# A change to a kernel

A Trainium2 kernel in raw Bass. Each change is traced through the code before it is run; then its result is given, and at the end why.

## The inputs

From the reference program:

~~~python
D_MODEL = 1024
BATCH = 1
SEQ = 512
DEPTH = 1
CHUNK = 64
MIX_WIDTH = D_MODEL
CONV_W = MIX_WIDTH // 2
LRU_W = MIX_WIDTH - CONV_W
N_CONV_HEADS = 8
N_LRU_HEADS = 8
CONV_HD = CONV_W // N_CONV_HEADS
LRU_HD = LRU_W // N_LRU_HEADS
SHORT_CONV_K = 3
LRU_CONV_K = 4
LRU_C = 8.0
N_IN = 3 * CONV_W + 2 * LRU_W
PEER_HEADS = 8
PEER_TOPK = 16
N_KEYS = 128
N_EXPERTS = N_KEYS * N_KEYS
PEER_DK = 128
PEER_DK_HALF = PEER_DK // 2
PEER_BLOCK = 128
EPS = 1e-6
Q_BLOCK = 128
A_HEADS = 8
A_HEAD_DIM = 64
A_WIDTH = A_HEADS * A_HEAD_DIM
B_HEADS = 8
B_Q_RANK = 256
B_KV_RANK = 128
B_NOPE = 64
B_ROPE = 32
B_V_DIM = 64
B_WIDTH = B_HEADS * B_V_DIM
ROPE_BASE = 10000.0
FFN_HIDDEN = 2816
NORM_EPS = 1e-6
NEG_INF = -1e30
IN_SIZES = (A_WIDTH, A_WIDTH, A_WIDTH, A_HEADS, B_Q_RANK, B_KV_RANK, B_ROPE, D_MODEL, D_MODEL)
IN_WIDTH = 3 * A_WIDTH + A_HEADS + B_Q_RANK + B_KV_RANK + B_ROPE + 2 * D_MODEL
_drawn_inputs = setup_inputs
def setup_inputs(seed=0):
    out = dict(first_inputs(seed))
    for name, value in second_inputs(seed + 1).items():
        if name != "x":
            out[name + "_2"] = value
    return out
def setup_inputs(seed=0):
    import zlib
    import numpy as np
    out = dict(_drawn_inputs(seed))
    spreads = {}
    factors = {'norm1_g': 4.772,
     'conv_b_b': 2.77,
     'b_r': 8.0,
     'b_i': 8.0,
     'gn_a': 8.0,
     'gn_b': 8.0,
     'norm2_g': 6.252,
     'norm_mix_g_2': 3.368,
     'q_a_norm_g_2': 8.0,
     'kv_a_norm_g_2': 8.0,
     'b_gate_2': 8.0,
     'norm_ffn_g_2': 6.956}
    for name, (base, spread) in spreads.items():
        noise = np.random.default_rng([zlib.crc32(name.encode()), seed]).standard_normal(out[name].shape)
        drawn = base * np.exp(spread * noise) if base else spread * noise
        out[name] = __import__('jax').numpy.asarray(drawn.astype(out[name].dtype))
    for name, factor in factors.items():
        out[name] = (out[name] * factor).astype(out[name].dtype)
    return out
~~~

## The kernel

This version passes the check below. Parts that the changes do not touch are left out, as marked.

~~~python
import math
from contextlib import ExitStack
import numpy as np
import concourse.bass as bass
from concourse import mybir
F32 = mybir.dt.float32
F32R = mybir.dt.float32r
I32 = mybir.dt.int32
U32 = mybir.dt.uint32
ALU = mybir.AluOpType
ACT = mybir.ActivationFunctionType
AX_X = mybir.AxisListType.X
P = 128
T = 512
D = 1024
KD = D // P
TB = T // P
# ... lines 18 to 21 left out
HEAD_DIM = 64
# ... lines 23 to 57 left out
HEAD_SUMS = 16
# ... lines 59 to 84 left out
class Signal:
    def __init__(self, sem, step, values, counting):
        self.sem, self.step, self.count, self.values, self.counting = sem, step, 0, values, counting
    def inc(self, key):
        self.count += self.step
        if self.counting:
            assert key not in self.values, key
            self.values[key] = self.count
        assert self.values[key] == self.count, key
        return self.sem, self.step
# ... lines 95 to 98 left out
    def also(self, key, of):
        self.values[key] = self.values[of]
    def now(self):
        return self.sem, self.count
class Banks:
# ... lines 104 to 109 left out
        self.at, self.before, self.owner, self.taken = {}, {}, {}, {}
    def take(self, key, among):
        tensor, numbers = min(among, key=lambda choice: max(self.taken.get(n, -1) for n in choice[1]))
        self.before[key] = [self.owner[n] for n in numbers if n in self.owner]
        for n in numbers:
            self.owner[n], self.taken[n] = key, len(self.at)
        self.at[key] = tensor
        return tensor
# ... lines 118 to 145 left out
HALVES = (slice(0, T // 2), slice(T // 2, T))
# ... lines 147 to 154 left out
def build(nc, a, out_cols, values, counting):
    with ExitStack() as ctx:
        def sb(name, shape, dt=F32, scope=ctx):
            return scope.enter_context(nc.sbuf_tensor(name, shape, dt))
# ... lines 159 to 197 left out
        banks = Banks([ctx.enter_context(nc.psum_tensor(f"bank{i}", [P, T], F32)) for i in range(N_BANKS - 4)], bank_pairs)
# ... lines 199 to 201 left out
        scope = ExitStack()
        x = sb("residual", [P, KD, T], F32, scope)
        scope.close()
        scope = ExitStack()
# ... lines 206 to 208 left out
        scope = ExitStack()
# ... lines 210 to 217 left out
        square = sb("square", [P, 2, T])
        scaled = sb("scaled", [P, 2, T])
        rms = sb("rms", [P, 96])
# ... lines 221 to 228 left out
        scope = ExitStack()
        c_act = sb("c_act", [P, D], F32, scope)
        y = sb("y", [P, 8, T], F32, scope)
        ada_raw = [sb(f"ada_raw{i}", [P, D], F32, scope)[:] for i in range(RING)] \
            + [y[:, 2 * i:2 * i + 2, :].rearrange("p k t -> p (k t)") for i in range(RING)]
        ada_scratch = sb("ada_scratch", [P, D], F32, scope)
# ... lines 235 to 243 left out
        conv_pad = sb("conv_pad", [P, 2, T + 2], F32, scope)
        gate_c = sb("gate_c", [P, 2, T], F32, scope)
        a_square = sb("a_square", [P, T], F32, scope)
# ... lines 247 to 253 stand in the diff
        c_column = rms[:, 80:88]
        y_hi = [h_hi[:, c, :] for c in range(4)] + [lru_hi[:, c, :] for c in range(4)]
        y_lo = [h_lo[:, c, :] for c in range(4)] + [lru_lo[:, c, :] for c in range(4)]
        scope.close()
        scope = ExitStack()
# ... lines 259 to 271 left out
        sums16 = sb("sums", [P, 4, TOPK, TOPK], F32, route)
# ... lines 273 to 287 left out
        place_at = square[:, 0, 0:SCATTERED * HEADS * TOPK].rearrange("p (b c) -> p b c", b=SCATTERED).bitcast(U32)
        share = square[:, 1, 0:SCATTERED * HEADS * TOPK].rearrange("p (b c) -> p b c", b=SCATTERED)
        q_tile = scaled
# ... lines 291 to 299 left out
        c_late = sb("c_late", [P, D], F32, scope)
# ... lines 301 to 319 left out
        scope = ExitStack()
# ... lines 321 to 326 left out
        scope = ExitStack()
# ... lines 328 to 330 left out
        scope = ExitStack()
# ... lines 332 to 334 left out
        scope = ExitStack()
# ... lines 336 to 341 left out
        scope = ExitStack()
# ... lines 343 to 378 left out
        scope = ExitStack()
# ... lines 380 to 384 left out
        def const(name):
            lo, hi = CONST_AT[name]
            return consts[:, lo:hi]
        def col(name, i=0):
            c = COLUMN_AT[name] + i
            return columns[:, c:c + 1]
# ... lines 391 to 394 left out
        def temporary(k):
            return ((scaled, square)[k // 2 % 2])[:, k % 2, :]
# ... lines 397 to 469 left out
        def tensor():
            M = nc.tensor
            def take(key, among=banks.tensors):
                bank = banks.take(key, among)
                for before in banks.before[key]:
                    for done in (act, dve):
                        if before in done:
                            M.wait_ge(*done[before])
                return bank
# ... lines 479 to 495 left out
            def product(key, n, m_hi, m_lo, ready=None, order=range(KD), at=0, width=T, among=banks.tensors):
                bank = take(key, among)
                tiles = [(at + k * P, k) for k in order]
                partial(key, bank, n, m_hi, m_lo, tiles, True, True, ready, width).then_inc(*pe.inc(key))
# ... lines 500 to 503 left out
            def sums(key, tiles, at, groups=False, blocks=range(TB)):
                n = 2 if groups else 1
                picked = const("head_pick") if groups else const("ones")[:, 0:1]
                for tb in blocks:
                    for i, tile in enumerate(tiles):
                        ins = M.matmul(stat_bank[:, at + n * tb:at + n * tb + n], tile[:, tb * P:tb * P + P], picked,
                                       start=i == 0, stop=i == len(tiles) - 1)
                ins.then_inc(*pe.inc(key))
            def spread(key, at, expanded_values=None, blocks=range(TB)):
                bank = take(key)
                for tb in blocks:
                    r = rms[:, at + tb:at + tb + 1].broadcast_to([P, P]) if expanded_values is None \
                        else expanded_values[:, tb * P:tb * P + P]
                    ins = M.matmul(bank[:, tb * P:tb * P + P], r, const("ident"), start=True, stop=True)
                ins.then_inc(*pe.inc(key))
# ... lines 519 to 530 left out
            def shift_columns(half):
                M.wait_ge(*act["ada_row", half])
                for q in range(4):
                    at = ROWS_AT + 4 * half + q
                    ins = M.matmul(stat_bank[:, at:at + 1], ada_row[0:1, half, q * P:(q + 1) * P], const("ones")[0:1, 0:1],
# ... lines 536 to 540 left out
            sums("x_sum", [x_parts[0]], 0)
            row = [take(("ada_row", half)) for half in range(2)]
# ... lines 543 to 545 left out
            spread("x_spread", 0)
            shift_row(0, rows[2:4], row[0])
            pe.also(("ada_row", 0), ("ada", rows[3]))
# ... lines 549 to 551 left out
            pe.also(("ada_row", 1), ("ada", rows[7]))
            shift_columns(1)
            ready = h_ready("h1")
            together = [take(("in", i)) for i in range(TOGETHER)]
# ... lines 556 to 572 left out
            for c in range(4):
                M.wait_ge(*dve["xc", c])
                for g in range(2):
                    bank = take(("gate", c, g))
                    M.matmul(bank[:], gate_w[:, g, c, :], xc[:, c, :], start=True, stop=True).then_inc(*pe.inc(("gate", c, g)))
            for i in range(8, 17):
# ... lines 579 to 598 stand in the diff
            def out_tiles(tiles):
                for k, bank in enumerate(out_banks):
                    ins = partial(("out", k), bank, BLOCK_AT["w_out", k], y_hi, y_lo, [(c * P, c) for c in tiles],
# ... lines 602 to 613 stand in the diff
            def third(bank, w, k, m, t, start=False, stop=False):
                return M.matmul(bank[:, HALVES[t]], w[:, k * P:(k + 1) * P], m[:, HALVES[t]], start=start, stop=stop)
            def last_out_high(t):
                for i, k in enumerate([4, 5, 6, 7, 0, 1, 2, 3]):
                    third(last_banks[t], w_hi[last_out % SPLIT], k, y_lo[k], t, start=i == 0)
                    third(last_banks[t], w_hi[last_out % SPLIT], k, y_hi[k], t)
            def last_out_low(t):
                for k in [4, 5, 6, 7, 0, 1, 2, 3]:
# ... lines 622 to 629 stand in the diff
            M.wait_ge(*lo_done(last_out))
# ... lines 631 to 644 stand in the diff
            for t in range(2):
                for k in range(KD):
                    M.wait_ge(*act["h2_hi", t, k])
                    M.wait_ge(*dve["h2_lo", t, k])
                    for h, n in enumerate(first_q):
# ... lines 650 to 652 left out
                        third(q_banks[h], w_hi[n % SPLIT], k, h_lo_tiles[k], t, start=k == 0)
                        third(q_banks[h], w_hi[n % SPLIT], k, h_hi_tiles[k], t)
                        ins = third(q_banks[h], w_lo[n % SPLIT], k, h_hi_tiles[k], t, stop=k == KD - 1)
# ... lines 656 to 664 stand in the diff
                if h:
                    M.wait_ge(*act["q", h - 1])
                    if h == 1:
                        M.wait_ge(*keys_landed["keys"])
                    for c in range(2):
                        bank = take(("score", h - 1, c))
# ... lines 671 to 678 left out
            def own_tokens():
                for c in range(2):
                    bank = take(("own_x", c), single_banks)
                    for k in range(4):
                        for part in (h_hi, h_lo):
                            ins = M.matmul(bank[:, k * P:(k + 1) * P], part[:, 4 * c + k, DT:T].bitcast(F32), const("ident"),
                                           start=part is h_hi, stop=part is h_lo)
                    ins.then_inc(*pe.inc(("own_x", c)))
            def turn_chosen(tb):
                bank = take(("turn", tb), single_banks)
                M.wait_ge(*dve["routed", tb])
                for n in range(3):
                    ins = M.transpose(bank[:, n * P:(n + 1) * P], chosen[:, n, :], const("ident"))
                ins.then_inc(*pe.inc(("turn", tb)))
            def place(tb, quad):
                M.wait_ge(*act["hot_weight", tb, quad])
                tokens, weights = hot[quad % N_HOT][:, 0], hot_weight[quad % N_HOT]
                pair = take(("place", tb, quad), banks.pairs)
# ... lines 697 to 700 left out
                pe.also(("place", (tb, quad)), ("place", tb, quad))
# ... lines 702 to 856 left out
            def att_values(head_no):
# ... lines 858 to 864 left out
                for kb in range(TB):
                    blocks = slice(4 * kb, 3 * kb + TB)
# ... lines 867 to 912 left out
            for f in range(FFN_TILES):
                product(("ffn_gate", f), BLOCK_AT["w_ffn_gate", f], h_hi_tiles, h_lo_tiles, h_ready("h4") if f == 0 else None)
                if f == 0:
# ... lines 916 to 918 left out
                    sums("x3_sum", [scaled[:, 0, :], square[:, 1, :]], 0)
                product(("ffn_up", f), BLOCK_AT["w_ffn_up", f], h_hi_tiles, h_lo_tiles)
                if f == 0:
                    M.wait_ge(*dve["x3_rstd"])
                    spread("ffn_scale", 0)
            for m in range(KD - 1):
                bank = take(("down", m))
# ... lines 926 to 932 left out
            down_banks = [take(("down", KD - 1, t)) for t in range(2)]
# ... lines 934 to 946 left out
                if c == 2:
                    ins.then_inc(*pe.inc(("down", KD - 1, t)))
            for c in range(3):
# ... lines 950 to 969 stand in the diff
            def split_hi(limit):
                while split[0] < min(limit, len(PLAN)):
# ... lines 972 to 976 left out
                    S.activation(w_hi[n % SPLIT][:, 0:w], w_raw[n % RAW][:, 0:w], ACT.Copy).then_inc(*hi_done.inc(n))
                    split[0] += 1
            def load_sqrt(name):
                S.activation(rms[0:1, 95:96], col("eps")[0:1], ACT.Sqrt).then_inc(*act.inc(name + "_table"))
            def square_half(name, t):
                S.wait_ge(*dve[name, KD - 1, t])
                S.activation(square[:, 1, HALVES[t]], x[:, KD - 1, HALVES[t]], ACT.Square) \
# ... lines 984 to 990 stand in the diff
            def row_copy(half):
                S.wait_ge(*pe["ada_row", half])
                S.activation(ada_row[0:1, half, :], banks["ada_row", half][0:1, :], ACT.Copy).then_inc(*act.inc(("ada_row", half)))
            def h1_high(k):
                S.wait_ge(*dve["shift1", k // 4])
                S.wait_ge(*dve["h1_scaled", k])
                S.activation(h_hi[:, k, :], temporary(k), ACT.Identity, bias=ada[:, k:k + 1]).then_inc(*act.inc(("h1_hi", k)))
# ... lines 998 to 1006 left out
            root("x_root", 0, TB, D)
# ... lines 1008 to 1020 left out
            for c in range(4):
# ... lines 1022 to 1025 left out
                S.activation(padded[:, c % 2, 3:T + 3], banks["in", 2 * c][:], ACT.Copy).then_inc(*act.inc(("in", 2 * c)))
# ... lines 1027 to 1029 left out
            for c in range(4):
                for g, (dst, bias) in enumerate(((r_gate, "b_r"), (i_gate, "b_i"))):
                    S.wait_ge(*pe["gate", c, g])
                    S.activation(dst[:, c, :], banks["gate", c, g][:], ACT.Sigmoid, bias=col(bias, c)) \
                        .then_inc(*act.inc(("gate", c, g)))
            def gate_copy(c):
# ... lines 1036 to 1040 left out
                S.activation(gate_c[:, c % 2, :], banks["in", n][:], ACT.Copy).then_inc(*act.inc(("in", n)))
# ... lines 1042 to 1044 left out
            for c in range(4):
                S.activation(u_fac[:, c, :], r_gate[:, c, :], ACT.Tanh, scale=decay[:, c:c + 1]).then_inc(*act.inc(("tanh", c)))
                S.wait_ge(*act["tanh", c])
                S.activation(r_gate[:, c, :], r_gate[:, c, :], ACT.Exp, scale=minus_decay[:, c:c + 1]) \
# ... lines 1049 to 1051 left out
            for c in range(4):
                S.wait_ge(*dve["u_square", c])
                S.activation(u_fac[:, c, :], u_fac[:, c, :], ACT.Sqrt).then_inc(*act.inc(("u_root", c)))
            gate_copy(2)
            split_hi(14 + 2 + 3)
            def head_squares(tiles):
                for c in tiles:
                    S.wait_ge(*dve["y", c])
                    if c in (6, 7):
                        S.wait_ge(*pe["head_sum", c - 2])
                    if c in (0, 1):
                        S.wait_ge(*(pool if c else dve)["y_lo", 6 + c])
                    if c == 2:
                        S.wait_ge(*pe["head_sum", 0])
# ... lines 1066 to 1105 stand in the diff
                    S.wait_ge(*pool[name + "_added", k - 2])
                S.activation(scaled[:, 0, :] if k == 0 else square[:, k % 2, :], x[:, k, :], ACT.Square) \
                    .then_inc(*act.inc((name + "_square", k)))
# ... lines 1109 to 1123 left out
            def h2_high(t, k):
                S.wait_ge(*dve["h2_scaled", t, k])
                S.activation(h_hi[:, k, HALVES[t]], temporary(k)[:, HALVES[t]], ACT.Identity, bias=ada[:, 24 + k:25 + k]) \
# ... lines 1127 to 1137 left out
            for h in range(HEADS + 1):
                if h < HEADS:
# ... lines 1140 to 1145 left out
                    S.activation(q_tile[:, h % 2, :], banks["q", h][:], ACT.Copy).then_inc(*act.inc(("q", h)))
                    if h == 2:
                        S.activation(c_late[:], c_act[:], ACT.Copy).then_inc(*act.inc("c_late"))
                if h:
                    for c in range(2):
                        S.wait_ge(*pe["score", h - 1, c])
                        S.activation(scores[:, :, h - 1, c, :], banks["score", h - 1, c][:].rearrange("p (t n) -> p t n", t=TB),
                                     ACT.Copy).then_inc(*act.inc(("score", h - 1, c)))
# ... lines 1154 to 1166 left out
            def own_tokens():
                S.wait_ge(*dve["routed", 0])
                for c in range(2):
                    S.wait_ge(*pe["own_x", c])
                    S.activation(own[:, c * T:(c + 1) * T], banks["own_x", c][:], ACT.Copy).then_inc(*act.inc(("own_x", c)))
# ... lines 1172 to 1178 left out
            def turned(tb):
                S.wait_ge(*pe["turn", tb])
                S.activation(route_hi[tb % 2][:], banks["turn", tb][:, 2 * P:3 * P], ACT.Copy).then_inc(*act.inc(("route_hi", tb)))
                S.activation(chosen_t[tb % 2][:].rearrange("p n t -> p (n t)"), banks["turn", tb][:, 0:3 * P], ACT.Copy) \
                    .then_inc(*act.inc(("turn", tb)))
            def placed(tb, quad):
# ... lines 1185 to 1191 left out
                S.activation(placed_at(tb, quad), placed_part(tb, quad, 0), ACT.Copy).then_inc(*act.inc(("placed", tb, quad)))
# ... lines 1193 to 1217 left out
            def mix_hi(i, n):
# ... lines 1219 to 1227 left out
                S.activation(mixed[PAIR[g]][0][:, n, 0:DT], hidden[g % 2][:, n, :], ACT.Copy).then_inc(*act.inc(("mix_hi", g, n)))
            for i, g in enumerate(MIX_ORDER):
# ... lines 1230 to 1236 left out
                for k in range(KD):
# ... lines 1238 to 1245 left out
                    if i == len(MIX_ORDER) - 1:
# ... lines 1247 to 1251 left out
                        for s in range(2):
# ... lines 1253 to 1255 left out
                            S.activation(scaled[:, s, :] if first else square[:, s, :], x[:, k, :], ACT.Square,
                                         scale=col("final", k) if s else 1.0).then_inc(*act.inc(("x2_square", s, k)))
# ... lines 1258 to 1264 left out
            S.activation(r_new, r_new, ACT.Sqrt, bias=col("eps"), scale=1.0 / D).then_inc(*act.inc("x2_new"))
            split_hi(BLOCK_AT["w_latent2", 1] + 3)
            S.wait_ge(*pe["h_scale"])
            S.activation(h_scale[:], banks["h_scale"][:], ACT.Copy).then_inc(*act.inc("h_scale"))
            split_hi(BLOCK_AT["w_latent2", 2] + 3)
            for t in range(2):
                S.wait_ge(*dve["latent", t])
                S.activation(square[:, t, :], latent[:, t, :], ACT.Square).then_inc(*act.inc(("latent_square", t)))
            def hi_of_latent(n):
# ... lines 1274 to 1277 left out
                S.activation(latent_hi[n], temporary(n % 2), ACT.Identity, bias=0.0).then_inc(*act.inc(("latent_hi", n)))
            def copy(key, dst, src, wait, scale=1.0):
                S.wait_ge(*wait)
                S.activation(dst, src, ACT.Copy, scale=scale).then_inc(*act.inc(key))
            for n in range(8):
                split_hi(BLOCK_AT["w_qk2", n] + 3)
                if n == 0:
# ... lines 1285 to 1287 left out
                    S.activation(square[:, 0, :], latent[:, 2, :], ACT.Square).then_inc(*act.inc(("latent_square", 2)))
# ... lines 1289 to 1332 left out
            def gate_2(n):
                S.wait_ge(*dve["gates", n])
                S.activation(gate_tile(n), gate_tile(n), ACT.Tanh, bias=gate_bias[:, n:n + 1], scale=0.5).then_inc(*act.inc(("gate_2", n)))
# ... lines 1336 to 1407 left out
            for m2 in range(4):
                split_hi(BLOCK_AT["w_branch_b", m2] + 3)
                for n in range(2):
                    k = 2 * m2 + n
                    S.wait_ge(*dve["merged", k])
                    S.activation(merged_hi[:, k, :], merged[:, k, :], ACT.Copy, scale=0.5).then_inc(*act.inc(("merged_hi", k)))
            for k in range(KD):
                split_hi(BLOCK_AT["w_out2", k] + 3)
                S.wait_ge(*dve["x3", k])
                S.activation(h_hi[:, k, :], x[:, k, :], ACT.Copy, scale=col("norm_ffn", k)).then_inc(*act.inc(("h4_hi", k)))
                x_squares("x3", k)
            for f in range(FFN_TILES):
                split_hi(BLOCK_AT["w_ffn_gate", f] + 3)
                if f == 0:
# ... lines 1422 to 1425 left out
                    S.activation(ffn_scale[:], banks["ffn_scale"][:], ACT.Copy).then_inc(*act.inc("ffn_scale"))
# ... lines 1427 to 1431 left out
                S.activation(f_hi[:, f, :], s, ACT.Copy).then_inc(*act.inc(("f_hi", f)))
# ... lines 1433 to 1443 left out
        def vector():
# ... lines 1445 to 1456 left out
            def chain(ins, key=None):
                steps[0] += 1
                ins.then_inc(*dve.inc(key or ("step", steps[0])))
                V.wait_ge(*dve.now())
# ... lines 1461 to 1484 left out
            def rstd(root, key, at, n):
                V.wait_ge(*act[root])
                V.reciprocal(rms[:, at:at + n], rms[:, at:at + n]).then_inc(*dve.inc(key))
# ... lines 1488 to 1547 left out
            for c in range(4):
                V.wait_ge(*act["in", 2 * c])
                chain(V.tensor_scalar(xc[:, c, :], padded[:, c % 2, 0:T], col("conv_b", c), col("conv_bias", c), ALU.mult, ALU.add))
                for j in range(1, 4):
                    chain(V.scalar_tensor_tensor(xc[:, c, :], padded[:, c % 2, j:j + T], col("conv_b", 4 * j + c),
# ... lines 1553 to 1555 left out
            def conv_mult(c):
# ... lines 1557 to 1562 left out
                chain(V.tensor_scalar(y[:, c, :], conv_pad[:, c % 2, 0:T], col("conv_a", c), None, ALU.mult))
                for j in range(1, 3):
                    chain(V.scalar_tensor_tensor(y[:, c, :], conv_pad[:, c % 2, j:j + T], col("conv_a", 4 * j + c),
                                                 y[:, c, :], ALU.mult, ALU.add))
            def conv_gate(c):
                V.wait_ge(*pe["in", 10 + 3 * c])
                V.tensor_tensor(y[:, c, :], banks["in", 10 + 3 * c][:], y[:, c, :], ALU.mult).then_inc(*dve.inc(("in", 10 + 3 * c)))
                dve.also(("y", c), ("in", 10 + 3 * c))
# ... lines 1571 to 1573 left out
            def lru_factor(c):
# ... lines 1575 to 1577 left out
                chain(V.tensor_tensor(a_square[:], r_gate[:, c, :], r_gate[:, c, :], ALU.mult))
                V.scalar_tensor_tensor(u_fac[:, c, :], a_square[:], 1.0, u_fac[:, c, :], ALU.add, ALU.mult) \
# ... lines 1580 to 1595 left out
                lru_output(c)
            conv_mult(2)
            ada_tile(24)
# ... lines 1599 to 1640 stand in the diff
            def add_to_x(k, product, key, gate=None, done=None):
                V.wait_ge(*pe[done or product])
                if gate is None:
# ... lines 1644 to 1647 left out
                dve.also(key, product)
            def add_half(name, product, t, gate=1.0):
                V.wait_ge(*pe[product, KD - 1, t])
                V.scalar_tensor_tensor(x[:, KD - 1, HALVES[t]], banks[product, KD - 1, t][:, HALVES[t]], gate, x[:, KD - 1, HALVES[t]],
                                       ALU.mult, ALU.add).then_inc(*dve.inc((name, KD - 1, t)))
                dve.also((product, KD - 1, t), (name, KD - 1, t))
            for k in range(KD - 1):
                add_to_x(k, ("out", k), ("x1", k), ada[:, 16 + k:17 + k])
                ada_tile(33 + k)
                if k == KD - 2:
                    ada_columns(24, 32, 0.0, "shift2")
                    ada_columns(32, 40, 1.0, "scale2")
                    V.wait_ge(*dve["scale2"])
# ... lines 1661 to 1678 stand in the diff
            for t in range(2):
                for k in range(KD):
# ... lines 1681 to 1688 stand in the diff
                before = [None] * len(chains)
                for turn in zip(*chains):
                    for n, step in enumerate(turn):
# ... lines 1692 to 1704 left out
            def sums_of_two(h):
                s0, s1 = top_s[:, h:h + 2, 0, :], top_s[:, h:h + 2, 1, :]
                chain(V.tensor_tensor(pair_sums[:, :, 0:WIDE * TOPK].rearrange("p n (a b) -> p n a b", b=TOPK),
                                      s0[:, :, 0:WIDE].unsqueeze(3).broadcast_to([P, 2, WIDE, TOPK]),
                                      s1.unsqueeze(2).broadcast_to([P, 2, WIDE, TOPK]), ALU.add))
                chain(V.tensor_tensor(pair_sums[:, :, WIDE * TOPK:CANDIDATES].rearrange("p n (a b) -> p n a b", b=WIDE),
                                      s0[:, :, WIDE:TOPK].unsqueeze(3).broadcast_to([P, 2, TOPK - WIDE, WIDE]),
                                      s1[:, :, 0:WIDE].unsqueeze(2).broadcast_to([P, 2, TOPK - WIDE, WIDE]), ALU.add))
# ... lines 1713 to 1725 left out
            def route_tokens(tb):
# ... lines 1727 to 1735 left out
                chain(V.scalar_tensor_tensor(top_f[:].rearrange("p h c b -> p (h c) b"),
                                             const("iota16").unsqueeze(1).broadcast_to([P, 2 * HEADS, TOPK]), float(KEY_STEP),
# ... lines 1738 to 1935 left out
            def latent_scaled(t, spread):
                if t == 2:
                    V.wait_ge(*dve["latent_lo", 0])
                V.scalar_tensor_tensor(temporary(t % 2), latent[:, t, :], col("q_norm", t) if t < 2 else col("kv_norm"),
                                       banks[spread][:], ALU.mult, ALU.mult).then_inc(*dve.inc(("latent_scaled", t)))
# ... lines 1941 to 1943 left out
            def low_of_scaled(key, dst, src, scale, hi, wait):
                V.wait_ge(*wait)
                V.scalar_tensor_tensor(dst, src, scale, hi.bitcast(F32), ALU.mult, ALU.subtract).then_inc(*dve.inc(key))
            def lows_of_heads(key, p, src, scale, wait, keys):
# ... lines 1948 to 2032 left out
            def reciprocal(u):
                V.wait_ge(*act["att", u])
                V.reciprocal(stats[:, u, 2:3], stats[:, u, 1:2]).then_inc(*dve.inc(("att_sum", u)))
# ... lines 2036 to 2120 left out
            for k in range(KD):
                split_lo(BLOCK_AT["w_out2", k] + 2)
                V.wait_ge(*x_returned[k][k])
                V.scalar_tensor_tensor(x[:, k, :], x[:, k, :], col("final", k), final_rstd[:], ALU.mult, ALU.mult) \
# ... lines 2125 to 2128 left out
                V.scalar_tensor_tensor(h_lo[:, k, :], x[:, k, :], col("norm_ffn", k), h_hi[:, k, :].bitcast(F32),
                                       ALU.mult, ALU.subtract).then_inc(*dve.inc(("h4_lo", k)))
            for f in range(FFN_TILES):
                s = silu[:, f % 2, :]
                split_lo(BLOCK_AT["w_ffn_gate", f] + 2)
                if f == 0:
                    rstd("x3_root", "x3_rstd", 0, TB)
# ... lines 2136 to 2147 left out
            for m in range(KD - 1):
                split_lo(BLOCK_AT["w_ffn_down", m, 2] + 2)
                add_to_x(m, ("down", m), ("x4", m), done=("down", m, 2))
# ... lines 2151 to 2161 stand in the diff
            def split_lo(limit):
                while split[0] < min(limit, len(PLAN)):
                    n = split[0]
                    if n in POOL_LOW:
                        w = block_width(n)
                        G.wait_ge(*hi_done[n])
                        G.tensor_tensor(w_lo[n % SPLIT][:, 0:w], w_raw[n % RAW][:, 0:w], w_hi[n % SPLIT][:, 0:w].bitcast(F32),
                                        ALU.subtract).then_inc(*lo_pool.inc(n))
                    split[0] += 1
            def x_adds(name, k, ready):
                if k == 1:
                    G.wait_ge(*act[name + "_square", 0])
                if 1 < k < KD - 1:
                    G.wait_ge(*pool[name + "_added", k - 1])
                if 0 < k < KD - 1:
                    G.wait_ge(*ready)
# ... lines 2178 to 2183 stand in the diff
                split_lo(i + 2)
            G.memset(conv_pad[:, :, 0:2], 0.0).then_inc(*pool.inc("conv_pad"))
            for i in range(8, 18):
                split_lo(i + 2)
            def head_lo(c):
                G.wait_ge(*act["y_hi", c])
                G.tensor_tensor(y_lo[c], temporary(c), y_hi[c].bitcast(F32), ALU.subtract).then_inc(*pool.inc(("y_lo", c)))
# ... lines 2191 to 2204 left out
            def load_rows(q):
                kind, c = divmod(q, HEADS * TOPK)
                if q == 0:
                    G.wait_ge(*dve["routed", TB - 1])
                if q >= ROWS:
                    G.wait_ge(*dve["row", q - ROWS])
                G.indirect_dma_start(out=rows[q % ROWS], out_offset=None, in_=a[("rows_u", "rows_v")[kind]],
                                     in_offset=bass.IndirectOffsetOnAxis(ap=row_at[:, c:c + 1], axis=0)) \
                    .then_inc(*rows_landed[q % ROWS].inc(q))
            for tb in range(SCATTERED):
                for h in range(HEADS):
                    if h == 0:
                        G.wait_ge(*zeros_stored[tb][N_GROUPS - 1])
                        G.wait_ge(*dve["routed", tb])
                    else:
                        G.wait_ge(*scattered[tb][h - 1, TOPK - 1])
                    for n in range(TOPK):
                        c = h * TOPK + n
                        G.indirect_dma_start(out=coef_store[:], out_offset=bass.IndirectOffsetOnAxis(ap=place_at[:, tb, c:c + 1], axis=0),
# ... lines 2224 to 2227 left out
            for tb in range(SCATTERED):
                G.wait_ge(*scattered[tb][HEADS - 1, TOPK - 1])
            G.wait_ge(*stage_stored[0][DT // TOK - 2])
            G.wait_ge(*stage_stored[1][DT // TOK - 1])
            def load_group(i):
                if i < len(MIX_ORDER):
                    g = MIX_ORDER[i]
                    if i >= 2:
                        G.wait_ge(*dve["mix_lo", MIX_ORDER[i - 2], GROUP - 1])
# ... lines 2237 to 2241 left out
                    if g < KEPT:
                        G.wait_ge(*hidden_stored[g % 2][g, HALF])
# ... lines 2244 to 2262 left out
            for k in range(KD - 1):
                for s in range(2):
                    if k:
                        G.wait_ge(*act["x2_square", s, k])
                        if k > 1:
                            G.wait_ge(*pool["x2_added", s, k - 1])
# ... lines 2269 to 2272 left out
            for u, (kind, h, i) in enumerate(UNITS):
                p = prob[u % 4][:, 0:(i + 1) * P]
                G.wait_ge(*dve["att_sum", u])
                G.tensor_scalar(p, p, stats[:, u, 2:3], None, ALU.mult).then_inc(*pool.inc(("att_prob", u)))
# ... lines 2277 to 2282 left out
            for f in range(FFN_TILES):
                G.wait_ge(*act["silu", f])
                if f == 0:
                    G.wait_ge(*act["ffn_scale"])
                G.tensor_tensor(silu[:, f % 2, :], silu[:, f % 2, :], ffn_scale[:], ALU.mult).then_inc(*pool.inc(("silu", f)))
            for m in range(KD - 1):
                x_adds("x4", m, act["x4_square", m])
        def sync():
# ... lines 2291 to 2307 left out
            def store_zeros():
                if zeroed[0] < SCATTERED * N_GROUPS:
                    tb, g = divmod(zeroed[0], N_GROUPS)
                    Y.dma_start(coefs[g, :, 8 * tb:8 * tb + 8].rearrange("p s j t -> p s (j t)"),
                                zeros[:].unsqueeze(1).broadcast_to([P, P // TOK, P])).then_inc(*zeros_stored[tb].inc(g))
# ... lines 2313 to 2419 left out
            for i, tiles in enumerate((q_rot_a, q_rot_b)):
                Y.dma_start(tiles[0:MASKED, :, :].bitcast(F32), rot_store[:, 4 * i:4 * i + 4, :]).then_inc(*q_rot_landed[i].inc(i))
# ... lines 2422 to 2434 left out
            for t in range(2):
                for k in range(0, KD, 2):
                    Y.wait_ge(*dve["result", t, k + 1])
                    Y.dma_start(out_cols[:, k:k + 2, HALVES[t]], x[:, k:k + 2, HALVES[t]]).then_inc(*out_stored.inc((t, k)))
# ... lines 2439 to 2544 left out
~~~

## The check

Each version is built for the chip and then run in the instruction-level simulator with its race detector on. The run must end, and the outputs must be finite and agree with the reference within bounds. A version can fail by a data race, a semaphore race, a deadlock, NaN or inf, wrong values, a read of memory that it has not written, or a refusal by the build. The simulator fills memory that was never written with NaN and refuses most reads of bytes that still belong to an earlier tile. The race detector takes semaphore waits and drains, with what follows from them, as order. Queue order serves between TensorE's matmuls and transposes, except in the row-tile case below; on another engine it does not order a compute instruction's write after an earlier compute instruction's read, whatever the distance. It also counts as data races, when nothing orders them, two engines on one PSUM bank and 32-partition quadrant, reads included; two matmuls from different row tiles of one tiling mode into one bank and quadrant; and two Pool instructions in which different Q7 cores both read or both write the same 16 partitions, the cores being counted from each operand's start partition. A wait on an engine's compute instruction covers its earlier compute instructions. Most reads of SBUF or PSUM bytes last written under another tensor's name are refused, padding included.

## Change 1, to the kernel above

~~~diff
--- before.py
+++ after.py
@@ -247,7 +247,7 @@
         sb("lru_spacer", [P, HEADS], F32, scope)
         lru_hi = sb("lru_hi", [P, 4, T], F32R, scope)
         lru_lo = sb("lru_lo", [P, 4, T], F32R, scope)
-        expanded = [a_square, sb("expanded", [P, T], F32, scope)]
+        head_ones = sb("head_ones", [P, P], F32, scope)
         decay, minus_decay = lam_t[:, 3, :], lam_t[:, 4, :]
         x_parts = [xc[:, k, :] for k in range(4)] + [r_gate[:, k, :] for k in range(4)]
         ada_row = u_fac
@@ -579,20 +579,17 @@
                 product(("in", i), i, h_hi_tiles, h_lo_tiles)
             def head_sums(tiles):
                 for c in tiles:
+                    bank = take(("head_sum", c))
                     M.wait_ge(*act["head_square", c])
-                    sums(("head_sum", c), [square[:, c % 2, :]], HEAD_SUMS + 8 * c, groups=True)
-            def head_spreads(tiles):
-                for c in tiles:
-                    M.wait_ge(*act["expanded", c])
-                    spread(("head_spread", c), 0, expanded[c % 2])
-            M.wait_ge(*act["x_root"])
-            head_sums([4, 5, 6, 7])
+                    M.matmul(bank[:], head_ones[:], square[:, c % 2, :], start=True, stop=True).then_inc(*pe.inc(("head_sum", c)))
+            M.wait_ge(*pool["head_ones", 1])
+            head_sums([4, 5])
             product(("in", 17), 17, h_hi_tiles, h_lo_tiles)
-            head_spreads([4, 5, 6, 7])
+            head_sums([6, 7])
             product(("in", 18), 18, h_hi_tiles, h_lo_tiles)
-            M.wait_ge(*act["head_root", 4])
-            head_sums([0, 1, 2])
+            head_sums([0, 1])
             product(("in", 19), 19, h_hi_tiles, h_lo_tiles)
+            head_sums([2])
             def y_ready(c):
                 return [act["y_hi", c], (pool if c % 2 else dve)["y_lo", c]]
             out_banks = [take(("out", k)) for k in range(2)]
@@ -602,12 +599,9 @@
                                   tiles[0] == 4, tiles[-1] == 3, y_ready if k == 0 else None)
                     if tiles[-1] == 3:
                         ins.then_inc(*pe.inc(("out", k)))
-            head_spreads([0, 1, 2])
             out_tiles([4, 5, 6, 7])
-            M.wait_ge(*act["head_root", 0])
             head_sums([3])
             out_tiles([0, 1, 2])
-            head_spreads([3])
             out_tiles([3])
             for k in range(2, KD - 1):
                 product(("out", k), BLOCK_AT["w_out", k], y_hi, y_lo, None, order=[4, 5, 6, 7, 0, 1, 2, 3])
@@ -622,8 +616,11 @@
                     ins = third(last_banks[t], w_lo[last_out % SPLIT], k, y_hi[k], t, stop=k == 3)
                 ins.then_inc(*pe.inc(("out", KD - 1, t)))
             def half_sums(name, t):
+                bank = take((name + "_sum", t))
                 M.wait_ge(*act[name + "_square", KD - 1, t])
-                sums((name + "_sum", t), [scaled[:, 0, :], square[:, 1, :]], 0, blocks=(2 * t, 2 * t + 1))
+                M.matmul(bank[:, HALVES[t]], const("ones"), scaled[:, 0, HALVES[t]], start=True, stop=False)
+                M.matmul(bank[:, HALVES[t]], const("ones"), square[:, 1, HALVES[t]], start=False, stop=True) \
+                    .then_inc(*pe.inc((name + "_sum", t)))
             last_out = BLOCK_AT["w_out", KD - 1]
             last_banks = [take(("out", KD - 1, t)) for t in range(2)]
             M.wait_ge(*hi_done[last_out])
@@ -631,14 +628,10 @@
             last_out_high(0)
             last_out_low(0)
             last_out_high(1)
-            M.wait_ge(*act["head_root", 3])
             M.wait_ge(*pool["x1_added", 6])
             half_sums("x1", 0)
             last_out_low(1)
             block_over[last_out] = ("out", KD - 1, 1)
-            M.wait_ge(*dve["x1_rstd", 0])
-            spread(("x1_spread", 0), 0, blocks=(0, 1))
-            M.wait_ge(*act["x1_root", 0])
             half_sums("x1", 1)
             first_q = [BLOCK_AT["w_q", h] for h in range(2)]
             q_banks = [take(("q", h)) for h in range(2)]
@@ -656,9 +649,6 @@
                         if t == 1 and k == KD - 1:
                             ins.then_inc(*pe.inc(("q", h)))
                             block_over[n] = ("q", h)
-                    if t == 0 and k == 1:
-                        M.wait_ge(*dve["x1_rstd", 1])
-                        spread(("x1_spread", 1), 0, blocks=(2, 3))
             for h in range(HEADS + 1):
                 if 2 <= h < HEADS:
                     product(("q", h), BLOCK_AT["w_q", h], h_hi_tiles, h_lo_tiles)
@@ -950,20 +940,14 @@
                 down_high(0, c)
                 down_low(0, c)
             down_high(1, 0)
-            M.wait_ge(*act["x3_root"])
             M.wait_ge(*pool["x4_added", 6])
             half_sums("x4", 0)
             down_low(1, 0)
             down_high(1, 1)
-            M.wait_ge(*dve["x4_rstd", 0])
-            spread(("x4_spread", 0), 0, blocks=(0, 1))
             down_low(1, 1)
             down_high(1, 2)
             down_low(1, 2)
-            M.wait_ge(*act["x4_root", 0])
             half_sums("x4", 1)
-            M.wait_ge(*dve["x4_rstd", 1])
-            spread(("x4_spread", 1), 0, blocks=(2, 3))
         def scalar():
             S = nc.scalar
             split = [0]
@@ -984,7 +968,8 @@
                     .then_inc(*act.inc((name + "_square", KD - 1, t)))
             def root_half(name, t):
                 S.wait_ge(*pe[name + "_sum", t])
-                root((name + "_root", t), 2 * t, 2, D)
+                at = banks[name + "_sum", t][:, HALVES[t]]
+                S.activation(at, at, ACT.Sqrt, bias=col("eps"), scale=1.0 / D).then_inc(*act.inc((name + "_root", t)))
             def root(key, at, n, width):
                 S.activation(rms[:, at:at + n], stat_bank[:, at:at + n], ACT.Sqrt, bias=col("eps"),
                              scale=1.0 / width).then_inc(*act.inc(key))
@@ -1066,40 +1051,34 @@
                     if c == 3:
                         S.wait_ge(*pe["head_sum", 1])
                     S.activation(square[:, c % 2, :], y[:, c, :], ACT.Square).then_inc(*act.inc(("head_square", c)))
-                at = HEAD_SUMS + 8 * tiles[0]
-                S.wait_ge(*pe["head_sum", tiles[-1]])
-                root(("head_root", tiles[0]), at, 8 * len(tiles), HEAD_DIM)
-            def head_expand(tiles):
+            def head_roots(tiles):
                 for c in tiles:
-                    at = HEAD_SUMS + 8 * c
-                    if c == tiles[0]:
-                        S.wait_ge(*dve["head_rstd", c])
-                    if c in (6, 7):
-                        S.wait_ge(*pe["head_spread", c - 2])
-                    if c in (0, 1):
-                        S.wait_ge(*pe["head_spread", 6 + c])
-                    if c in (2, 3):
-                        S.wait_ge(*pe["head_spread", c - 2])
-                    S.activation(expanded[c % 2][:].rearrange("p (n d) -> p n d", d=HEAD_DIM),
-                                 rms[:, at:at + 8].unsqueeze(2).broadcast_to([P, 8, HEAD_DIM]), ACT.Copy) \
-                        .then_inc(*act.inc(("expanded", c)))
+                    S.wait_ge(*pe["head_sum", c])
+                    S.activation(banks["head_sum", c][:], banks["head_sum", c][:], ACT.Sqrt, bias=col("eps"), scale=1.0 / HEAD_DIM) \
+                        .then_inc(*act.inc(("head_root", c)))
             def head_hi(tiles):
                 for c in tiles:
                     S.wait_ge(*dve["y_scaled", c])
                     if c == 0:
                         S.wait_ge(*pe["in", 19])
                     S.activation(y_hi[c], temporary(c), ACT.Identity, bias=0.0).then_inc(*act.inc(("y_hi", c)))
-            head_squares([4, 5, 6, 7])
+            head_squares([4, 5])
+            head_roots([4, 5])
+            head_squares([6, 7])
             gate_copy(3)
-            head_expand([4, 5, 6, 7])
-            head_hi([4, 5, 6, 7])
+            head_hi([4, 5])
+            head_roots([6, 7])
+            head_hi([6, 7])
             split_hi(18 + 3)
-            head_squares([0, 1, 2])
+            head_squares([0, 1])
+            head_roots([0, 1])
             split_hi(19 + 3)
-            head_expand([0, 1, 2])
-            head_hi([0, 1, 2])
+            head_squares([2])
+            head_hi([0, 1])
+            head_roots([2])
+            head_hi([2])
             head_squares([3])
-            head_expand([3])
+            head_roots([3])
             head_hi([3])
             def x_squares(name, k):
                 if k > 2:
@@ -1599,42 +1578,34 @@
             conv_gate(2)
             ada_tile(25)
             ada_tile(26)
-            def head_rstd(tiles):
-                rstd(("head_root", tiles[0]), ("head_rstd", tiles[0]), HEAD_SUMS + 8 * tiles[0], 8 * len(tiles))
             def head_lo(c):
                 if c % 2 == 0:
                     V.wait_ge(*act["y_hi", c])
                     low(("y_lo", c), y_lo[c], temporary(c), y_hi[c])
             def head_norms(tiles):
                 for c in tiles:
-                    V.wait_ge(*pe["head_spread", c])
-                    if c in (6, 7):
-                        V.wait_ge(*pe["head_sum", c])
+                    V.wait_ge(*act["head_root", c])
+                    chain(V.reciprocal(banks["head_sum", c][:], banks["head_sum", c][:]))
                     if c == 0:
                         V.wait_ge(*dve["y_lo", 4])
                     if c == 1:
                         V.wait_ge(*pool["y_lo", 5])
-                    if c in (2, 3):
-                        V.wait_ge(*pe["head_sum", 2 if c == 2 else 3])
-                    V.scalar_tensor_tensor(temporary(c), y[:, c, :], col("gn", c), banks["head_spread", c][:], ALU.mult, ALU.mult) \
-                        .then_inc(*dve.inc(("head_spread", c)))
-                    dve.also(("y_scaled", c), ("head_spread", c))
+                    V.scalar_tensor_tensor(temporary(c), y[:, c, :], col("gn", c), banks["head_sum", c][:], ALU.mult, ALU.mult) \
+                        .then_inc(*dve.inc(("head_sum", c)))
+                    dve.also(("y_scaled", c), ("head_sum", c))
                     if c != tiles[0]:
                         head_lo(c - 1)
                 head_lo(tiles[-1])
-            head_rstd([4, 5, 6, 7])
             ada_tile(27)
             ada_tile(28)
             head_norms([4, 5, 6, 7])
             conv_mult(3)
             ada_tile(29)
             ada_tile(30)
-            head_rstd([0, 1, 2])
             conv_gate(3)
             ada_tile(31)
             ada_tile(32)
             head_norms([0, 1, 2])
-            head_rstd([3])
             head_norms([3])
             ada_columns(16, 24, 0.0, "late")
             V.wait_ge(*dve["late"])
@@ -1661,18 +1632,18 @@
                     V.tensor_tensor(gain2[:], ada[:, 32:40], cols("norm2", 8), ALU.mult).then_inc(*dve.inc("gain2"))
             add_half("x1", "out", 0, ada[:, 23:24])
             split_lo(BLOCK_AT["w_q", 1] + 1)
-            rstd(("x1_root", 0), ("x1_rstd", 0), 0, 2)
             add_half("x1", "out", 1, ada[:, 23:24])
             V.wait_ge(*dve["gain2"])
             def h2_scaled(t, k):
                 if k == 0:
-                    V.wait_ge(*pe["x1_spread", t])
+                    V.wait_ge(*act["x1_root", t])
+                    chain(V.reciprocal(banks["x1_sum", t][:, HALVES[t]], banks["x1_sum", t][:, HALVES[t]]))
                 if k >= 4:
                     V.wait_ge(*dve["h2_lo", t, k - 4])
                 V.scalar_tensor_tensor(temporary(k)[:, HALVES[t]], x[:, k, HALVES[t]], gain2[:, k:k + 1],
-                                       banks["x1_spread", t][:, HALVES[t]], ALU.mult, ALU.mult).then_inc(*dve.inc(("h2_scaled", t, k)))
+                                       banks["x1_sum", t][:, HALVES[t]], ALU.mult, ALU.mult).then_inc(*dve.inc(("h2_scaled", t, k)))
                 if k == KD - 1:
-                    dve.also(("x1_spread", t), ("h2_scaled", t, k))
+                    dve.also(("x1_sum", t), ("h2_scaled", t, k))
             def h2_lo(t, k):
                 V.wait_ge(*act["h2_hi", t, k])
                 low(("h2_lo", t, k), h_lo[:, k, HALVES[t]], temporary(k)[:, HALVES[t]], h_hi[:, k, HALVES[t]], ada[:, 24 + k:25 + k])
@@ -1681,8 +1652,6 @@
                     h2_scaled(t, k)
                     if k:
                         h2_lo(t, k - 1)
-                    if t == 0 and k == 1:
-                        rstd(("x1_root", 1), ("x1_rstd", 1), 2, 2)
                 h2_lo(t, KD - 1)
             split_lo(BLOCK_AT["w_q", 2] + 1)
             def lockstep(*chains):
@@ -2151,11 +2120,11 @@
             split_lo(len(PLAN))
             for t in range(2):
                 add_half("x4", "down", t)
-                rstd(("x4_root", t), ("x4_rstd", t), 2 * t, 2)
-                V.wait_ge(*pe["x4_spread", t])
+                V.wait_ge(*act["x4_root", t])
+                chain(V.reciprocal(banks["x4_sum", t][:, HALVES[t]], banks["x4_sum", t][:, HALVES[t]]))
                 for k in range(KD):
                     V.scalar_tensor_tensor(x[:, k, HALVES[t]], x[:, k, HALVES[t]], col("norm_final", k),
-                                           banks["x4_spread", t][:, HALVES[t]], ALU.mult, ALU.mult).then_inc(*dve.inc(("result", t, k)))
+                                           banks["x4_sum", t][:, HALVES[t]], ALU.mult, ALU.mult).then_inc(*dve.inc(("result", t, k)))
         def gpsimd():
             G = nc.gpsimd
             split = [0]
@@ -2178,6 +2147,12 @@
                     G.tensor_tensor(scaled[:, 0, :], scaled[:, 0, :], square[:, k % 2, :], ALU.add) \
                         .then_inc(*pool.inc((name + "_added", k)))
             G.memset(zeros[:], 0.0).then_inc(*pool.inc("zeros"))
+            G.memset(head_ones[:], 0.0).then_inc(*pool.inc("head_zeros"))
+            G.wait_ge(*pool["head_zeros"])
+            for h in range(2):
+                r = slice(h * HEAD_DIM, (h + 1) * HEAD_DIM)
+                G.memset(head_ones[r, r], 1.0).then_inc(*pool.inc(("head_ones", h)))
+                G.wait_ge(*pool["head_ones", h])
             split_lo(1)
             G.memset(padded[:, :, 0:3], 0.0).then_inc(*pool.inc("pad"))
             for i in range(8):
~~~

### Trace

1. The hunks, in order.
- Allocation: `expanded` (2 KiB per partition) is replaced by `head_ones` [128,128] fp32 (512 B).
- PE `head_sums`: takes a full bank per tile, one matmul `head_ones.T @ square`, N=512; `head_spreads` is dropped.
- PE out section: spreads and the `head_root` waits are dropped.
- PE `half_sums`: takes a bank keyed `(name+"_sum", t)`, two matmuls with `const("ones")`, N=256.
- PE x1, q and x4 sections: spreads and root/rstd waits are dropped.
- ACT `root_half` and `head_roots`: Sqrt in place in PSUM; new call order.
- DVE `head_norms`, `h2_scaled`, result loop: reciprocal in place in PSUM, then the product reads that bank.
- Pool: three memsets fill `head_ones`.

2. Values and operands. `head_ones` is block-diagonal, so each partition gets its 64-channel head sum per token, scaled by `1.0 / HEAD_DIM`. `half_sums` adds 128 partitions of `scaled[:,0]` and `square[:,1]`, scaled by `1.0 / D`. PSUM writes by ACT and DVE are fp32, a 4-byte dtype. Each DVE instruction has one PSUM tensor input. `const("ones")` is used as lhsT and must be 128 wide; its width is in lines left out. The Pool memsets are each followed by a wait on themselves, and PE waits `pool["head_ones", 1]` before the first read.

3. Bank release. `take` waits on `done[before]` for act and dve when the previous owner's key exists there. `dve["head_sum", c]` is set on the last reader, `dve["x1_sum", t]` at k=7. The x4 banks are the last taken; `("x4_sum",0)` is taken while both down banks are newer, and `min` picks the oldest. Inside a bank the order is PE, `S.wait_ge(*pe[...sum])`, `V.wait_ge(*act[...root])`, `chain`, product, so no two engines overlap.

4. Deadlock through bank rotation? PE takes sum4, sum5, in17, sum6, sum7, in18, sum0, sum1, in19, sum2, out0, out1, sum3. DVE runs norms 4–7, `conv_mult(3)`, `conv_gate(3)` (needs in19), norms 0–2, norm 3. Sum3 needs a bank other than out0 and out1; all earlier owners are released before norm 3. In19 needs an owner released before `conv_gate(3)`: sum4–7 and in17 qualify, given more than three or four banks. `gate_copy(3)` now precedes `head_roots([6,7])` on ACT; it reads in17 or in18, and its waits are left out. If in18, PE issues sums 6,7 first, then in18, which does not need ACT's roots unless the rotation is short. No cycle is visible.

5. `square` against `temporary`. `temporary(k) = (scaled, square)[k//2 % 2][:, k%2]`: c=4,5,0,1 use `scaled`; c=6,7,2,3 use `square[:,0]`, `square[:,1]`.
- Squares 6,7 wait `pe["head_sum", c-2]`, the readers of those slots.
- DVE writes temporary(6) after `act["head_root",6]`, which waited `pe["head_sum",6]`; the dropped wait is covered, likewise for 7, 2, 3.
- Square 0 waits `dve["y_lo",6]`, square 1 `pool["y_lo",7]`; both followed `act["y_hi"]` of that tile, so ACT's own reads are covered.
- Square 2 waits `pe["head_sum",0]`; square 3 waits `pe["head_sum",1]`, and the earlier wait covered `y_lo 7`.
- temporary(0) waits `dve["y_lo",4]`, temporary(1) `pool["y_lo",5]`, unchanged.
- Square 2 writes `square[:,0]` and norm 2 rewrites it only after root 2. Closed.

6. `y_hi`/`y_lo` for c<4 alias `h_hi`/`h_lo`, read by in19. `head_hi` waits `pe["in",19]` at c=0; `head_lo(0)` and Pool's `head_lo(1)` wait on `act["y_hi"]`. On ACT `split_hi(19+3)` comes before that wait, and the weights of in19 were split earlier. This holds.

7. x1 halves. PE order: `half_sums("x1",0)`, `last_out_low(1)`, `half_sums("x1",1)`. DVE `h2_scaled(0,k)` writes `temporary(k)[:, HALVES[0]]` after `act["x1_root",0]`, which follows PE's reads of columns 0:256 of `scaled[:,0]` and `square[:,1]`. The t=1 sum reads columns 256:512, and `h2_scaled(1,0)` waits `x1_root 1`. Pool's adds are covered through `M.wait_ge(*pool["x1_added", 6])`. `square_half(t)` overwrites `square[:,1]`, last read by Pool's add at k=5; that ordering is unchanged by the diff. Does the removed `rstd(x1,0)` matter before `add_half("x1","out",1)`? That instruction touches `x[:,7,256:512]`, which no t=0 ACT step reads.

8. x4 halves: which waits left with the removed block? Old loop: `add_half`, `rstd`, `V.wait_ge(*pe["x4_spread", t])`. New: `act["x4_root", t]`, which follows `pe["x4_sum",t]`, `act["x4_square",7,t]`, `dve["x4",7,t]`. So the read of `x[:,7,half]` after `add_half` is ordered, and ACT's earlier reads of x are covered by the wait on a later ACT instruction. At t=1 `add_half` reads the other half of x and a down bank.

9. The in-place reciprocal at its neighbours. At t=1 the `chain` orders the product after the reciprocal. In `h2_scaled` with k≥1 the reads follow the same chain wait. ACT's root for t=1 works on a different bank from DVE's t=0 reads, since each `take` key differs and ownership waits apply. If x4_sum 1 reused the bank of an `add_to_x` owner, the key `product` in `dve` supplies the release.

10. `stat_bank` and `rms`. The dropped `head_root`, `x_root`, `x3_root` waits protected `stat_bank` writes that no longer exist here. Later writers of `stat_bank` column 0 (`x3_sum`, and sums in lines left out) come after PE waits on much later ACT instructions, which cover `x_root`. Some later users of `rms[:, 0:4]`, and those of 16:80, are in lines left out.

11. New bytes of `head_ones`. The tensor lies in the scope with `c_act` and `y`, in place of `expanded`, which was first written late. The memset now writes at the very start, on Pool, with no wait. Other scopes alias addresses: `x` in its closed scope and others in lines 206–228. `head_ones` sits after `lru_lo` deep in this scope; whether an early tensor of another scope shares those bytes is decided by lines left out. `padded` and `conv_pad` are also memset early in this phase. Later reuse of the bytes follows PE's last read, `head_sum 3`, through the out products.

12. Pool neighbours. `memset(zeros)` and `memset(head_ones)` write different tensors. The second block starts at partition 64; counted from its start, cores 0–3 write partitions 64–127, where cores 4–7 wrote the zero fill. `G.wait_ge(*pool["head_zeros"])` orders the two, and the wait on `("head_ones",1)` orders it before `split_lo(1)`.

13. Weighing. No printed line gives a fault. Open points rest on left-out lines: the width of `const("ones")`, aliasing of the early memset, and the bank count. The riskiest new access is DVE's write of `temporary(6)` into `square[:,0]` after the PE read, closed by `V.wait_ge(*act["head_root", c])` with `S.wait_ge(*pe["head_sum", c])`. The forecast is a pass.

Verdict before the run: it passes the check (chance of passing: 66 in 100).

### Result

The version passed the check. It also gave the right result on a Trainium2 chip.

## Why change 1 passed

A near version failed with a data race:

~~~text
RaceCondition: Serialization hazard (Pool instruction with Q7 core 0 writing SBUF partitions 64-79 then Pool instruction with Q7 core 4 writing SBUF partitions 64-79): the earlier instruction is Pool instruction #8 and engine Pool is only synchronized with Pool instructions through #6 when the current instruction issues; two Q7 cores both reading, or both writing, the same 16 SBUF partitions at the same time can corrupt data and hang the Pool engine (seen on trn2 hardware). Make the Pool engine wait for the earlier instruction's completion before it issues the current one.
Earlier instruction:
[cut]
~~~

From that version to this one:

~~~diff
--- before.py
+++ after.py
@@ -2153,4 +2153,5 @@
                 r = slice(h * HEAD_DIM, (h + 1) * HEAD_DIM)
                 G.memset(head_ones[r, r], 1.0).then_inc(*pool.inc(("head_ones", h)))
+                G.wait_ge(*pool["head_ones", h])
             split_lo(1)
             G.memset(padded[:, :, 0:3], 0.0).then_inc(*pool.inc("pad"))
~~~

The weakest place is the new fill of `head_ones` on Pool. The rule comes from the message and the check: two Pool instructions whose different Q7 cores write the same 16 partitions need a wait between them, cores being counted from the operand's start partition. The block for h=1, `head_ones[r, r]` with r = 64:128, starts at partition 64, so its core 0 writes partitions 64-79. The next printed Pool writes over all 128 partitions are a `tensor_tensor` in `split_lo(1)`, if block 0 is in `POOL_LOW`, and `G.memset(padded[:, :, 0:3], 0.0)`; there core 4 owns 64-79. The tensors differ; the hazard goes by partitions.

The near version lacked `G.wait_ge(*pool["head_ones", h])` and failed with that pair: core 0, then core 4, on 64-79. Pool was synchronized only through #6, likely the zero fill waited on by `pool["head_zeros"]`, which makes #8 likely the h=1 block. The later instruction is not named. The wait at h=1 closes it. The Trainium skill, GPSIMD Engine Reference, says consecutive Pool instructions are no barrier between Q7 cores; the message adds that the overlap can corrupt data and hang Pool on trn2. The passing version ran right on a chip; no chip run of the near version is shown.

The trace in hindsight. Step 12 decided it: it counted cores from partition 64 and credited the wait on `("head_ones",1)` before `split_lo(1)`, the line the near version lacked. Step 9 gave a reason that is false for the x4 halves: neither ACT nor DVE sets the key `("x4_sum", 0)` in the printed code, so `take` has no ownership wait on that bank. The two sums land in different banks only because `min` picks the bank taken longest ago, as step 3 noted. Step 12 dismissed the two zero fills as "different tensors", which is not the rule's test; they are safe because both start at partition 0, so the same cores write the same partitions. Step 13 named `temporary(6)` as the riskiest access rather than the Pool block. Steps 2, 4, 10 and 11 rested on left-out lines: the width of `const("ones")`, the bank count, later `rms` users, aliasing of `head_ones`. The pass settles those doubts.

To carry over. When a change adds a Pool instruction whose operand starts at a partition other than 0, count the Q7 cores from that start and check that a wait or an explicit drain separates it from the Pool instructions before and after it in which a different Q7 core writes the same 16 partitions that it writes, or reads the same 16 partitions that it reads, whatever tensor they touch.
